# A change to a kernel

A Trainium2 kernel in raw Bass. Each change is traced through the code before it is run; then its result is given, and at the end why.

## The inputs

From the reference program:

~~~python
D_MODEL = 2048
BATCH = 1
SEQ = 256
DEPTH = 1
MLA_HEADS = 8
QK_NOPE = 128
QK_ROPE = 64
V_HEAD = 128
Q_LORA = 512
KV_LORA = 512
ROPE_THETA = 10000.0
SWA_Q_HEADS = 16
SWA_KV_HEADS = 2
SWA_GROUP = SWA_Q_HEADS // SWA_KV_HEADS
SWA_HEAD_DIM = 64
WINDOW = 128
BLOCK = 128
REL_BUCKETS = 32
REL_MAX_DIST = 128
MLP_HIDDEN = 4 * D_MODEL
EPS = 1e-6
MLA_WIDTH = MLA_HEADS * V_HEAD
SWA_WIDTH = SWA_Q_HEADS * SWA_HEAD_DIM
MIX_WIDTH = MLA_WIDTH + SWA_WIDTH
SWA_KV_WIDTH = SWA_KV_HEADS * SWA_HEAD_DIM
IN_WIDTH = Q_LORA + KV_LORA + QK_ROPE + SWA_WIDTH + 2 * SWA_KV_WIDTH
IN_SPLIT_POINTS = (
    Q_LORA,
    Q_LORA + KV_LORA,
    Q_LORA + KV_LORA + QK_ROPE,
    Q_LORA + KV_LORA + QK_ROPE + SWA_WIDTH,
    Q_LORA + KV_LORA + QK_ROPE + SWA_WIDTH + SWA_KV_WIDTH,
)
N_MEM = 256
D_MIX = D_MODEL
D_DELTA = D_MIX // 2
D_CONV = D_MIX - D_DELTA
DN_HEADS = 8
DN_HEAD_DIM = D_DELTA // DN_HEADS
DN_CONV_W = 4
DN_CHUNK = 64
CF_CONV_W = 31
XA_HEADS = 4
def setup_inputs(seed=0):
    out = dict(first_inputs(seed))
    for name, value in second_inputs(seed + 1).items():
        if name != "x":
            out[name + "_2"] = value
    return out
def setup_inputs(seed=0):
    import zlib
    import numpy as np
    out = dict(_drawn_inputs(seed))
    spreads = {}
    factors = {'q_a_norm': 6.762,
     'kv_a_norm': 4.733,
     'sinks': 5.742,
     'norm_mix_g_2': 3.559,
     'dn_norm_g_2': 8.0,
     'cf_dw_b_2': 3.141,
     'cf_ln_g_2': 19.651,
     'cf_ln_b_2': 19.602,
     'norm_xa_g_2': 8.0,
     'norm_mem_g_2': 8.0,
     'norm_mlp_g_2': 12.626,
     'norm_final_g_2': 8.004}
    for name, (base, spread) in spreads.items():
        noise = np.random.default_rng([zlib.crc32(name.encode()), seed]).standard_normal(out[name].shape)
        drawn = base * np.exp(spread * noise) if base else spread * noise
        out[name] = __import__('jax').numpy.asarray(drawn.astype(out[name].dtype))
    for name, factor in factors.items():
        out[name] = (out[name] * factor).astype(out[name].dtype)
    return out
~~~

## The kernel

This version passes the check below. Parts that the changes do not touch are left out, as marked.

~~~python
from contextlib import ExitStack
import numpy as np
import concourse.bass as bass
from concourse import mybir
P = 128
F32 = mybir.dt.float32
F32R = mybir.dt.float32r
BF16 = mybir.dt.bfloat16
I32 = mybir.dt.int32
ALU = mybir.AluOpType
ACT = mybir.ActivationFunctionType
AX = mybir.AxisListType.X
ADD, SUB, MUL, MAX, MIN = ALU.add, ALU.subtract, ALU.mult, ALU.max, ALU.min
# ... lines 14 to 28 left out
def constants():
# ... lines 30 to 33 left out
    parts = [
# ... lines 35 to 38 left out
        ("le", (i <= j) * 1.0),
        ("gt", (i > j) * 1.0),
# ... lines 41 to 49 left out
    at, cols = 0, []
# ... lines 51 to 55 left out
class Waits:
    def __init__(self, engine):
        self.engine, self.passed = engine, {}
    def wait_ge(self, name, sem, value):
        if self.passed.get(name, 0) < value:
            self.passed[name] = value
            self.engine.wait_ge(sem, value)
# ... lines 63 to 68 left out
class Marks:
    def __init__(self, counted=None, sems=None):
        self.counted, self.sems = counted, sems
        self.count, self.value, self.emptied = {}, {}, {}
    def up(self, sig, *key, by=1, frees=None):
        n = self.count[sig] = self.count.get(sig, 0) + by
        self.value[(sig, *key)] = n
        for use in () if frees is None else frees if isinstance(frees, (list, tuple)) else (frees,):
            self.emptied.setdefault(use.n, {})[sig] = n
        return (self.sems and self.sems[sig]), by
    def note(self, sig, *key):
        self.value[(sig, *key)] = self.count[sig]
    def empties(self, use, sig):
        self.emptied.setdefault(use.n, {})[sig] = self.count[sig]
    def dma(self, sig, *key):
        return self.up(sig, *key, by=16)
    def at(self, sig, *key):
        if self.counted is None:
            return sig, None, 0
        return sig, self.sems[sig], self.counted.value[(sig, *key)]
# ... lines 89 to 96 left out
        self.bank, self.n, self.before = bank, n, before
# ... lines 98 to 108 left out
class Memory:
    def __init__(self, nc, A, out):
        base = -(-nc.sbuf_base // 64) * 64
        at = [base]
# ... lines 113 to 141 left out
        def arena(name, shape, off, dt=F32):
            return place(name, shape, dt, ar0 + off)[0]
# ... lines 144 to 157 left out
        self.PF = inht("PF", [P, 2 + 256], 29824)
        self.WARM = inht("WARM", [P, 384], 0)
        self.PC = arena("PC", [P, 2, 1024], 0)
        self.PS = arena("PS", [P, 2, 1344], 8192)
        self.BIAS = arena("BIAS", [P, 16, 2, P], 18944)
        self.CT = arena("CT", [P, 2, 8, 256], 35328, F32R)
        self.KD = arena("KD", [P, 2, 2, 2, 64], 51712)
        self.KRT = arena("KRT", [P, 256], 53760)
# ... lines 166 to 171 stand in the diff
        self.ND = inht("ND", [P, 2, P], 28800)
        self.Q = inht("Q", [P, 2, 1536], 0)
        self.KV = inht("KV", [P, 2, 2048], 12288)
        self.QST = inh("QST", [P, 8, 256], 0)
        self.KTD = inh("KTD", [P, 2, 256], 8192)
        self.PTS = [[inh(f"PTS0{i}", [P, 2, 3, P], 10240 + 3072 * i) for i in range(2)],
                    [arena("PTS10", [P, 2, 3, P], 68096), inht("PTS11", [P, 2, 3, P], 28672)]]
        self.S = arena("S", [P, 2, 2, 2, 2, P], 59904)
        self.HB = []
        for i, o in enumerate((0, 6144, 12288, 18432, 24576, 59904)):
# ... lines 182 to 230 left out
    def cst(self, name):
        a, b = CONST_COLS[name]
        return self.CST[:, a:b]
    def bank(self, use):
        return self.ps[use.bank][:, :]
# ... lines 236 to 247 left out
    def turned(self, nm, part, kt):
# ... lines 249 to 261 left out
    def proj(self, ci, tb, c0, w):
        return self.PC[:, tb, c0:c0 + w] if ci < 2 else self.PS[:, tb, c0 - 1024:c0 - 1024 + w]
# ... lines 264 to 298 left out
    def bank(self):
        i, before = self.empty.pop(0)
        self.uses += 1
        return Use(i, self.uses, before)
# ... lines 303 to 311 left out
        i, before = self.sums[gs][tb]
# ... lines 313 to 422 left out
def plan_all(A):
# ... lines 424 to 499 left out
    def gen_swa():
# ... lines 501 to 518 left out
        p.now("swa")
# ... lines 520 to 528 left out
        for hg in (par, par + 2):
# ... lines 530 to 564 left out
    def gen_mla(h):
        u = h % 6
        hq = (0, 0, 1, 1, 1, 2, 2, 2)[h]
        while (not p.had("swa") or not p.had("kv", h // 2) or not p.had("rope", hq)
# ... lines 569 to 609 left out
    p.until(("swa",))
# ... lines 611 to 620 left out
    def mlp(tag, norm, ev_last, by_block=None):
        def turn(u, e, ci):
# ... lines 623 to 630 left out
        def ev_up(e):
            def evict(ci, own, i):
# ... lines 633 to 635 left out
                p.bg.append(turn(u, e, ci))
# ... lines 637 to 914 left out
        for tb in range(2):
# ... lines 916 to 920 left out
def rows_sig(key, kt):
# ... lines 922 to 928 left out
    if key == "w_out":
        if kt < 8:
            return f"mla{kt % 6}.v", "y", kt
        return f"swa{(kt - 8) // 2 % 2}.v", "y", (kt - 8) // 2
# ... lines 933 to 959 left out
def tensor_program(pe, on, m, M, plan):
    up, at, freed = M.up, M.at, M.freed
    ident = m.cst("ident")
# ... lines 963 to 984 left out
    def half(x):
# ... lines 986 to 1002 left out
        M.note("gemm.t", "end", x.key)
# ... lines 1004 to 1017 left out
    def half_turned(x):
        XX = m.HT if x.key[:2] == "m1" else m.XT
        for n in range(4):
# ... lines 1021 to 1036 left out
            if n == 3:
                M.note("gemm.t", x.i)
        M.note("gemm.t", "end", x.key)
# ... lines 1040 to 1042 left out
        for tb in range(2):
# ... lines 1044 to 1072 left out
    def onehot_turn(k, b0, b1):
        on.wait_ge(*at("bias.v", "onehot", k))
        on.wait_ge(*at("prep.v", "idb"))
        for g2, b in enumerate((b0, b1)):
# ... lines 1077 to 1083 left out
            t.then_inc(*up("bias.t", "turn", k, g2))
    @named
    def bias(k, g2, b):
        bk = m.bank(b)
        on.wait_ge(*at("bias.a", "turned", k, g2))
# ... lines 1089 to 1102 left out
        for tb in range(2):
# ... lines 1104 to 1106 left out
    def swa_keys(b):
        bk = m.bank(b)
        on.wait_ge(*at("swa.v", "keys"))
# ... lines 1110 to 1115 left out
        t.then_inc(*up("swa.t", "keys"))
    @named
    def swa_queries(pr, b):
# ... lines 1119 to 1124 left out
        for i in range(2):
            for tb in range(2):
                c = 64 + 128 * (2 * pr + i)
                t = pe.transpose(bk[:, i * 256 + tb * P:i * 256 + (tb + 1) * P], m.PS[:, tb, c:c + 128], ident)
        t.then_inc(*up("swa.t", "queries", pr))
    @named
    def swa_scores(par, hg, odd, b0, b1):
        k0, k1 = m.bank(b0), m.bank(b1)
        g = hg // 2
        on.wait_ge(*at("swa.a", "keys"))
        for s in freed(b0) + freed(b1):
            on.wait_ge(*s)
        for i in range(2):
            pb, tile = odd * 64, 2 * hg + i
            on.wait_ge(*at("swa.a", "queries", tile // 2))
# ... lines 1140 to 1145 left out
        t.then_inc(*up(f"swa{par}.t", "scores", hg, odd))
    @named
    def swa_turn(par, hg, *bs):
        sb = m.S[:, par, :, :, :, :]
        on.wait_ge(*at(f"swa{par}.v", "divided", hg))
        for tb, b in enumerate(bs):
            for s in freed(b):
                on.wait_ge(*s)
            for i in range(4):
                t = pe.transpose(m.bank(b)[:, i * P:(i + 1) * P], sb[:, i % 2, i // 2, tb, :], ident)
            t.then_inc(*up(f"swa{par}.t", "turn", hg, tb))
# ... lines 1157 to 1162 stand in the diff
            on.wait_ge(*s)
# ... lines 1164 to 1173 stand in the diff
        st, bk = f"mla{h % 6}", m.bank(b0)
        for s in freed(b0):
            on.wait_ge(*s)
        for c in q_tile(h):
            on.wait_ge(*at("evq.a", c))
            on.wait_ge(*at("evq.v", c))
        for tb in range(2):
            pe.transpose(bk[:, tb * P:(tb + 1) * P], m.Q[:, tb, 192 * h:192 * h + 128], ident)
        on.wait_ge(*at("rope.v", hq))
        for tb in range(2):
            t = pe.transpose(bk[:, 256 + tb * P:256 + (tb + 1) * P], m.Q[:, tb, 192 * h + 64:192 * h + 192], ident)
        t.then_inc(*up(st + ".t", "queries", h))
        bk = m.bank(b1)
        on.wait_ge(*at("evkv.a", h // 2))
        on.wait_ge(*at("evkv.v", h // 2))
        for s in freed(b1):
            on.wait_ge(*s)
        for tb in range(2):
# ... lines 1192 to 1195 left out
        st, bk, B = f"mla{h % 6}", m.bank(b), m.HB[h % 6]
# ... lines 1197 to 1207 left out
        st, bk = f"mla{h % 6}", m.bank(b)
# ... lines 1209 to 1215 left out
    def mla_value(h, b):
        st, bk, B = f"mla{h % 6}", m.bank(b), m.HB[h % 6]
# ... lines 1218 to 1220 left out
        v0, v1 = (m.KV[:, tb, 256 * h + 128:256 * h + 256] for tb in range(2))
        pe.matmul(bk[:, 0:256], v0, B["PT"][:, 0:256], stop=False, start=True)
        pe.matmul(bk[:, 128:256], v1, B["PT"][:, 256:384], start=False, stop=True).then_inc(*up(st + ".t", "value", h))
    @named
    def gate_turn(c, *bs):
        on.wait_ge(*at("mix.v", "gated", c))
        for pr, b in enumerate(bs):
# ... lines 1228 to 1236 left out
    def qkv_turn(kind, c, n, *bs):
        on.wait_ge(*at("mix.a", 4 + n))
        on.wait_ge(*at("mix.v", 4 + n))
        for pr, b in enumerate(bs):
# ... lines 1241 to 1247 left out
            t.then_inc(*up("qkv.t", "turn", n, pr))
    @named
    def v_turn(c, n, *bs):
        on.wait_ge(*at("qkv.v", "mul", n))
        for tb, b in enumerate(bs):
# ... lines 1253 to 1258 left out
    def qk_sum(n, *bs):
        qe = m.QE[n % 2][:, :, :].rearrange("p c t -> p (c t)")
        on.wait_ge(*at("qkv.a", "square", n))
        for pr, b in enumerate(bs):
            for s in freed(b):
                on.wait_ge(*s)
            pe.matmul(m.bank(b), m.cst("ones"), qe[:, pr * 512:(pr + 1) * 512],
                      start=True, stop=True).then_inc(*up("qkv.t", "sum", n, pr))
    @named
    def gates_sum(b):
# ... lines 1269 to 1272 left out
        for i in range(2):
            t = pe.matmul(bk[:, 8 * i:8 * i + 8], m.cst("le"), gv[:, i, :], start=True, stop=True)
        t.then_inc(*up("gates.t", "sum"))
    @named
    def cln_mean(b):
        for s in freed(b):
            on.wait_ge(*s)
        for c in range(8):
            on.wait_ge(*at("cconv.v", "added", 58 + c // 4))
            t = pe.matmul(m.bank(b)[:, 0:256], m.cst("mean"), m.AC[:, c, :], start=c == 0, stop=c == 7)
        t.then_inc(*up("cln.t", "mean"))
    @named
    def cln_var(b):
# ... lines 1286 to 1288 left out
        for c in range(8):
            t = pe.matmul(m.bank(b)[:, 0:256], m.cst("mean"), m.LNA[:, c, :], start=c == 0, stop=c == 7)
# ... lines 1291 to 1294 left out
    def d_steps(b, *bs):
        on.wait_ge(*at("delta.v", "decay", b))
        for hb, use in enumerate(bs):
            for s in freed(use):
                on.wait_ge(*s)
            pe.matmul(m.bank(use), m.cst("ones"), MI[:, 4 * hb:4 * hb + 4, :].rearrange("p h c -> p (h c)"),
# ... lines 1301 to 1303 left out
    def d_rows(b, *bs):
        on.wait_ge(*at("delta.v", "beta", b))
        for hb, use in enumerate(bs):
            for s in freed(use):
                on.wait_ge(*s)
            pe.matmul(m.bank(use), m.cst("ones"), MI[:, 4 * hb:4 * hb + 4, :].rearrange("p h c -> p (h c)"),
# ... lines 1310 to 1312 left out
    def d_pairs(b, hb, b0, b1, b2):
# ... lines 1314 to 1316 left out
        for s in freed(b0):
            on.wait_ge(*s)
        for i in range(4):
            k = m.KTn[:, 4 * hb + i, lo:hi]
            t = pe.matmul(m.bank(b0)[:, i * P:(i + 1) * P], k, k, start=True, stop=True)
# ... lines 1322 to 1324 left out
        for s in freed(b1):
            on.wait_ge(*s)
        for i in range(4):
            h = 4 * hb + i
            t = pe.matmul(m.bank(b1)[:, i * P:(i + 1) * P], m.KTn[:, h, lo:hi], m.QTn[:, h, lo:hi],
# ... lines 1330 to 1336 left out
    def turn_inverse(b, li, bs):
        for hb, use in enumerate(bs):
# ... lines 1339 to 1343 left out
            t.then_inc(*up("delta.t", "turn", b, li, hb))
# ... lines 1345 to 1351 left out
    def d_left(b, li, *bs):
        on.wait_ge(*at("delta.v", "level", b, li))
        for hb, use in enumerate(bs):
            on.wait_ge(*at("delta.a", "turned", b, li - 1, hb))
# ... lines 1356 to 1363 left out
    def d_right(b, li, *bs):
        for hb, use in enumerate(bs):
# ... lines 1366 to 1374 left out
    def d_seen(*bs):
        for hb, use in enumerate(bs):
# ... lines 1377 to 1385 left out
    def d_new(b, *bs):
        on.wait_ge(*at("delta.v", "vb", b))
        for hb, use in enumerate(bs):
# ... lines 1389 to 1427 left out
        for tb in range(2):
# ... lines 1429 to 1445 left out
    def x_turn(h, *bs):
# ... lines 1447 to 1449 left out
        for pr, b in enumerate(bs):
# ... lines 1451 to 1466 left out
        for tb in range(2):
# ... lines 1468 to 1482 left out
    def x_value(h, *bs):
        on.wait_ge(*at("xattn.a", "probs", h))
        on.wait_ge(*at("ld_vx"))
        for pr, b in enumerate(bs):
# ... lines 1487 to 1493 left out
            t.then_inc(*up("xattn.t", "value", h, pr))
# ... lines 1495 to 1497 left out
def scalar_program(act, on, m, M, plan):
    up, at, last, freed, dma = M.up, M.at, M.last, M.freed, M.dma
# ... lines 1500 to 1511 left out
    def rsqrt(sig, rs, ss, lv, scale):
        act.activation(lv, ss, ACT.Ln, scale=scale, bias=m.cst("eps")).then_inc(*up(sig))
# ... lines 1514 to 1524 left out
    def split_first(kk):
# ... lines 1526 to 1528 left out
        act.activation(m.WH[:, 0, cs], m.Wt[:, 0, cs], ACT.Copy).then_inc(*up("wsplit.a", 0, kk))
    @named
    def split(i, w):
# ... lines 1532 to 1535 left out
        act.activation(m.WH[:, i % NR, 0:2 * w], m.Wt[:, slot % NW, h * 2 * w:(h + 1) * 2 * w], ACT.Copy).then_inc(
            *up("wsplit.a", i))
    @named
    def norm_turn(nm, c, pr, b):
# ... lines 1540 to 1544 left out
        for kt in (k0, k0 + 1):
            act.activation(m.turned(nm, 0, kt), bk[:, (kt - k0) * 256:(kt - k0 + 1) * 256], ACT.Copy,
                           scale=m.g1(GAIN[nm], kt)).then_inc(*up(nm + ".a", "high", kt))
        M.empties(b, nm + ".a")
    @named
    def norm_rows(nm, c):
        for tb in range(2):
            on.wait_ge(*at("evlm1.v", c, tb))
            square_sum(nm + ".a", m.h_chunk(tb, c), m.small2(nm + ".sums1", 4)[:, tb, c:c + 1])
            M.note(nm + ".a", "row", c, tb)
    @named
    def norm_squares(nm, c):
        n = CHUNKS[nm]
        for tb in range(2):
# ... lines 1559 to 1561 left out
        M.note(nm + ".a", "squares")
    @named
    def norm_scale(nm):
# ... lines 1565 to 1567 left out
        if nm == "lnmix":
            on.wait_ge(*at(nm + ".v", "sum1"))
            rsqrt(nm + ".a", r1, ss, lv, scale)
            M.note(nm + ".a", "r1")
        on.wait_ge(*at(nm + ".v", "sum"))
        rsqrt(nm + ".a", rs, ss, lv, scale)
        M.note(nm + ".a", "rs")
# ... lines 1575 to 1583 left out
    def onehot_turn(k, *bs):
        if k:
            on.wait_ge(*at("bias.t", "bias", k - 1, 1))
        for g2, b in enumerate(bs):
            on.wait_ge(*at("bias.t", "turn", k, g2))
            act.activation(m.OHT[:, g2, :], m.bank(b).bitcast(BF16), ACT.Copy).then_inc(
                *up("bias.a", "turned", k, g2, frees=b))
    @named
    def bias(k, g2, b):
# ... lines 1593 to 1597 left out
        act.activation(m.BIAS[:, :, blk, k0:k0 + 32].rearrange("p h k -> p k h"),
                       m.bank(b).rearrange("p (k h) -> p k h", h=16), ACT.Copy).then_inc(
            *up("bias.a", "end", frees=b))
    @named
    def ev_win(ci, c0, w, acc, i):
        on.wait_ge(*at("gemm.t", i))
        on.wait_ge(*at("ln1.v", "scale"))
        act.activation(m.proj(ci, 0, c0, w), m.bank(acc[0])[:, 0:w], ACT.Copy, scale=m.small("ln1.rs", 2)[:, 0:1]
                       ).then_inc(*up("evwin.a", ci, frees=acc[0]))
    @named
    def swa_keys(b):
        on.wait_ge(*at("swa.t", "keys"))
        on.wait_ge(*at("ln1.v", "done", 15))
        on.wait_ge(*at("ln1.a", "squares"))
        act.activation(m.KTD[:, :, :].rearrange("p g t -> p (g t)"), m.bank(b), ACT.Copy).then_inc(
            *up("swa.a", "keys", frees=b))
    @named
    def swa_queries(pr, b):
        on.wait_ge(*at("swa.t", "queries", pr))
        act.activation(m.QST[:, 2 * pr:2 * pr + 2, :].rearrange("p a t -> p (a t)"), m.bank(b), ACT.Copy).then_inc(
            *up("swa.a", "queries", pr, frees=b))
# ... lines 1619 to 1626 left out
    def swa_scores(par, hg, odd, b0, b1):
        st = f"swa{par}"
        on.wait_ge(*at(st + ".t", "scores", hg, odd))
        swa_spare()
        if hg >= 2:
            on.wait_ge(*at(st + ".t", "turn", hg - 2, 1))
        act.activation(m.S[:, par, odd, :, :, :].rearrange("p i b k -> p (i b k)"), m.bank(b0), ACT.Copy).then_inc(
            *up(st + ".a", "scores", hg, odd, frees=b0))
    @named
    def swa_exp(par, hg, part):
        st = f"swa{par}"
        mx, ms, es, sums = (m.small(f"{st}.{n}", 8) for n in ("mx", "ms", "es", "sum"))
        v = m.S[:, par, :, :, :, :].rearrange("p o i b k -> p (o i b) k")
        on.wait_ge(*at(st + ".v", "shift", hg))
        if part == 0:
            act.activation(es, ms, ACT.Exp).then_inc(*up(st + ".a"))
        for i in range(4 * part, 4 * part + 4):
            act.activation(v[:, i, :], v[:, i, :], ACT.Exp, bias=mx[:, i:i + 1], accum_out=sums[:, i:i + 1]).then_inc(
                *up(st + ".a", "exp", hg))
# ... lines 1646 to 1659 stand in the diff
    def swa_value(par, hg, b):
        st, kt = f"swa{par}", 8 + 2 * hg
        on.wait_ge(*at(st + ".t", "value", hg))
        on.wait_ge(*at(*last_use_of_win()))
        high(st + ".a", ("y", hg), flat(m.XT[:, 0, kt:kt + 2, :]), m.bank(b))
    @named
    def ev_tok(key, c0, w, acc, i):
        kind, c = key[:-1], int(key[-1])
# ... lines 1668 to 1673 left out
        act.activation(dst[:, 0, c0:c0 + w], m.bank(acc[0])[:, 0:w], ACT.Copy, scale=m.small(nm + ".rs", 2)[:, 0:1]
                       ).then_inc(*up(f"ev{kind}.a", c, frees=acc[0]))
    def mla_free(h):
# ... lines 1677 to 1681 left out
        if h >= 6:
            on.wait_ge(*at(f"mla{h % 6}.t", "value", h - 6))
    @named
    def mla_turn(h, hq, b0, b1):
        st, bk, B = f"mla{h % 6}", m.bank(b0), m.HB[h % 6]
        on.wait_ge(*at(st + ".t", "queries", h))
        mla_free(h)
        act.activation(B["QQ"][:, :], bk, ACT.Copy).then_inc(*up(st + ".a", "queries", h, frees=b0))
    @named
    def mla_exp(h):
        st, pp = f"mla{h % 6}", m.HB[h % 6]["PP"]
# ... lines 1693 to 1699 left out
    def mla_probs(h, b):
        st = f"mla{h % 6}"
        on.wait_ge(*at(st + ".t", "probs", h))
        act.activation(m.HB[h % 6]["PT"][:, :], m.bank(b)[:, 0:384], ACT.Copy).then_inc(
            *up(st + ".a", "probs", h, frees=b))
    @named
    def mla_value(h, b):
        st = f"mla{h % 6}"
        on.wait_ge(*at(st + ".t", "value", h))
# ... lines 1709 to 1711 left out
    def ev_up(tag, n, e, ci, own, i):
        for j in range(4):
# ... lines 1714 to 1716 left out
            act.activation(m.XL[tag][:, n % 2, j, :], m.bank(own[j])[:, 256:512], ACT.Copy).then_inc(
# ... lines 1718 to 1729 left out
    def sig_log(sig, o):
# ... lines 1731 to 1733 left out
        act.activation(o, o, ACT.Ln, bias=m.cst("ones")[:, 0:1]).then_inc(*up(sig))
    @named
    def ev_mix(ci, c0, w, acc, i):
# ... lines 1737 to 1744 left out
        if ci < 2:
            act.activation(m.GA[:, 0, ci * 512:(ci + 1) * 512], o, ACT.Copy, scale=rs).then_inc(*up("mix.a", ci))
        elif ci < 4:
            if ci == 3:
                on.wait_ge(*at("mix.v", "gated", 0))
            act.activation(m.GE[:, 0, :], o, ACT.Copy, scale=rs).then_inc(*up("mix.a", ci))
        elif ci < 10:
            on.wait_ge(*(at("mix.t", "gated", 1, 1) if ci == 4 else at("qkv.t", "turn", ci - 5, 1)))
            act.activation(m.QB[:, 0, :], o, ACT.Copy, scale=rs).then_inc(*up("mix.a", ci))
        else:
            on.wait_ge(*at("qkv.t", "turn", 5, 1))
            on.wait_ge(*at("qkv.v", "tap", 5))
            act.activation(m.ZZ[:, 0, z0:z0 + wz], o[:, 0:wz], ACT.Copy, scale=rs).then_inc(*up("mix.a", ci))
            if wz < w:
                act.activation(m.BA[:, 0, :], o[:, wz:w], ACT.Copy, scale=rs).then_inc(*up("mix.a", "gates"))
        M.empties(acc[0], "mix.a")
# ... lines 1761 to 1768 left out
    def gate_log(c):
        sig_log("mix.a", m.QE2[:, :, :])
        M.note("mix.a", "log", c)
# ... lines 1772 to 1776 left out
    def gate_turn(c, *bs):
        on.wait_ge(*at("mix.v", "pad"))
        for pr, b in enumerate(bs):
            ct = 4 * c + 2 * pr
            on.wait_ge(*at("mix.t", "gated", c, pr))
            act.activation(m.CP[:, ct:ct + 2, 30:286], m.bank(b).rearrange("p (c t) -> p c t", c=2), ACT.Copy).then_inc(
                *up("mix.a", "turned", c, pr, frees=b))
    @named
    def conv_tap(k, j, g):
        on.wait_ge(*at("mix.a", "turned", 1, 1))
# ... lines 1787 to 1789 left out
        for i in range(4):
            w = 8 * j + 4 * g + i
            act.activation(m.PRD[k % 2][:, i, :], m.CP[:, 4 * g + i, j:j + 256], ACT.Copy, scale=m.CFW[:, w:w + 1]
                           ).then_inc(*up("cconv.a", k))
    @named
    def qkv_turn(kind, c, n, *bs):
        on.wait_ge(*at("mix.v", "pad2"))
        for pr, b in enumerate(bs):
            on.wait_ge(*at("qkv.t", "turn", n, pr))
            if n:
                on.wait_ge(*at("qkv.v", "tap", n - 1))
            act.activation(m.QC[:, 2 * pr:2 * pr + 2, 3:259], m.bank(b).rearrange("p (c t) -> p c t", c=2), ACT.Copy
                           ).then_inc(*up("qkv.a", "turned", n, frees=b))
    @named
    def qkv_tap(kind, c, n, j):
        if j:
            return
        on.wait_ge(*at("qkv.a", "turned", n))
# ... lines 1808 to 1811 left out
        for i in range(4):
            w = "qkv".index(kind) * 8 + 4 * c + i
            act.activation(m.QA[n % 2][:, i, :], m.QC[:, i, 0:256], ACT.Copy, scale=m.DNW[:, w:w + 1]).then_inc(
                *up("qkv.a", "tap", n, i))
    @named
    def qkv_abs(n):
# ... lines 1818 to 1824 left out
        M.note("qkv.a", "abs", n)
    @named
    def qkv_log(n):
# ... lines 1828 to 1831 left out
        act.activation(qe, qe, ACT.Ln, bias=m.cst("ones")[:, 0:1]).then_inc(*up("qkv.a", "log", n))
# ... lines 1833 to 1838 left out
    def v_turn(c, n, *bs):
# ... lines 1840 to 1844 left out
        for tb, b in enumerate(bs):
            on.wait_ge(*at("qkv.t", "v", c, tb))
            act.activation(m.VT[:, tb, 4 * c:4 * c + 4, :].rearrange("p h d -> p (h d)"), m.bank(b), ACT.Copy).then_inc(
# ... lines 1848 to 1854 left out
    def qk_sum(n, *bs):
        qe = flat(m.QE[n % 2][:, :, :])
        for pr, b in enumerate(bs):
            on.wait_ge(*at("qkv.t", "sum", n, pr))
            act.activation(qe[:, pr * 512:(pr + 1) * 512], m.bank(b), ACT.Ln, bias=m.cst("eps")).then_inc(
# ... lines 1860 to 1866 left out
    def gates_exp():
# ... lines 1868 to 1873 left out
        act.activation(nx, nx, ACT.Ln, bias=m.cst("ones")[:, 0:1]).then_inc(*up("gates.a", "nx"))
# ... lines 1875 to 1897 left out
    def cln_log(g4):
# ... lines 1899 to 1902 left out
        act.activation(m.LNA[:, cs, :], m.LNA[:, cs, :], ACT.Ln, bias=m.cst("ones")[:, 0:1]).then_inc(
# ... lines 1904 to 1913 left out
    def cln_high():
        for c in range(2):
            on.wait_ge(*at("cln.v", "mul", c))
            xs_free()
            act.activation(m.HT[:, 0, 8 + 4 * c:12 + 4 * c, :], m.LNA[:, 4 * c:4 * c + 4, :], ACT.Copy).then_inc(
                *up("cln.a", "high", c))
    @named
    def ev_spill(name, ci, c0, w, acc, i):
# ... lines 1922 to 1927 left out
        act.activation(m.KVS[:, 0, :], m.bank(acc[0]), ACT.Copy, scale=m.small("lnmem.rs", 2)[:, 0:1]).then_inc(
# ... lines 1929 to 1946 left out
    def d_pairs(b, hb, b0, b1, b2):
# ... lines 1948 to 1952 left out
        act.activation(heads((KB0, KB1)[b], hb), m.bank(b2), ACT.Copy).then_inc(*up("delta.a", "kb", b, hb, frees=b2))
    def turn_inverse(b, li, bs):
        if li == 0 and b:
            on.wait_ge(*at("out0.v", "sum"))
        for hb, use in enumerate(bs):
            on.wait_ge(*at("delta.t", "turn", b, li, hb))
            if li:
                on.wait_ge(*at("delta.a", "left", b, li, 1))
            act.activation(heads(MI, hb), m.bank(use), ACT.Copy).then_inc(
                *up("delta.a", "turned", b, li, hb, frees=use))
# ... lines 1963 to 1969 left out
    def d_left(b, li, *bs):
        if li > 1:
            on.wait_ge(*at("delta.t", "right", b, li - 1, 1))
        for hb, use in enumerate(bs):
            on.wait_ge(*at("delta.t", "left", b, li, hb))
            act.activation(heads(m.E0, hb), m.bank(use), ACT.Copy).then_inc(*up("delta.a", "left", b, li, hb, frees=use))
    @named
    def d_new(b, *bs):
        on.wait_ge(*at("delta.t", "left", b, 5, 1))
        for hb, use in enumerate(bs):
            on.wait_ge(*at("delta.t", "new", b, hb))
            act.activation(heads(DT, hb), m.bank(use), ACT.Copy).then_inc(*up("delta.a", "new", b, hb, frees=use))
    @named
    def d_out(b, *bs):
        for hb in range(2):
            on.wait_ge(*at("delta.t", "out", b, hb))
            act.activation(m.VT[:, b, 4 * hb:4 * hb + 4, :].rearrange("p h c -> p (h c)"), m.bank(bs[2 * hb]), ACT.Copy
                           ).then_inc(*up("delta.a", "out", b, hb, frees=bs[2 * hb]))
            if b == 0:
                on.wait_ge(*at("delta.t", "state", b, hb))
                act.activation(m.QTn[:, 4 * hb:4 * hb + 4, 0:P],
                               m.bank(bs[2 * hb + 1]).rearrange("p (h c) -> p h c", h=4), ACT.Copy).then_inc(
# ... lines 1992 to 2003 left out
    def o_rsqrt(b):
# ... lines 2005 to 2007 left out
        M.note(f"out{b}.a", "rs")
    @named
    def o_turn(pr, b):
        on.wait_ge(*at("turn_o.t", pr))
        xs_free()
        act.activation(flat(m.HT[:, 0, 2 * pr:2 * pr + 2, :]), m.bank(b), ACT.Copy, scale=m.COL2[:, 2:3]).then_inc(
# ... lines 2014 to 2026 left out
    def z_log(b, i):
# ... lines 2028 to 2031 left out
        act.activation(o, o, ACT.Ln, bias=m.cst("ones")[:, 0:1]).then_inc(*up("silu_z.a", "log", b, i))
# ... lines 2033 to 2041 left out
    def xk_turn(pr, b):
# ... lines 2043 to 2046 left out
        act.activation(flat(m.XKT[:, 2 * pr:2 * pr + 2, :]), m.bank(b), ACT.Copy).then_inc(
            *up("xattn.a", "keys", pr, frees=b))
    @named
    def ev_xq(ci, acc, i):
# ... lines 2051 to 2055 left out
        act.activation(m.QX[:, ci % 2, 0, :], m.bank(acc[0]), ACT.Copy, scale=m.small("lnxa.rs", 2)[:, 0:1]).then_inc(
            *up("xattn.a", "evict", ci, frees=acc[0]))
    def x_free(h):
        if h >= 2:
            on.wait_ge(*at("xattn.t", "value", h - 2, 1))
# ... lines 2061 to 2063 left out
    def x_turn(h, *bs):
        for pr, b in enumerate(bs):
            on.wait_ge(*at("xattn.t", "queries", h, pr))
            x_free(h)
            act.activation(flat(m.QXT[:, h % 2, 2 * pr:2 * pr + 2, :]), m.bank(b), ACT.Copy).then_inc(
                *up("xattn.a", "queries", h, pr, frees=b))
    @named
    def x_exp(h, b):
# ... lines 2072 to 2074 left out
        for tb in range(2):
# ... lines 2076 to 2078 left out
        M.empties(b, "xattn.a")
    @named
    def x_probs(h, b):
        on.wait_ge(*at("xattn.t", "probs", h))
        x_free(h)
        act.activation(m.PXT[:, h % 2, :, :].rearrange("p m t -> p (m t)"), m.bank(b), ACT.Copy).then_inc(
            *up("xattn.a", "probs", h, frees=b))
    @named
    def x_value(h, *bs):
        on.wait_ge(*at("gemm.t", "end", "w_out_2"))
        for pr, b in enumerate(bs):
            kt = 4 * h + 2 * pr
            on.wait_ge(*at("xattn.t", "value", h, pr))
            high("xattn.a", ("y", kt // 2), flat(m.HT[:, 0, kt:kt + 2, :]), m.bank(b))
    @named
    def ev_last(ci, c0, w, tb, acc, i):
        on.wait_ge(*at("last.v", "sum", ci, tb))
        square_sum("last.a", m.H[:, tb, c0:c0 + w], m.small2("last.sums", 4)[:, tb, ci:ci + 1])
        M.note("last.a", "squares", tb)
    @named
    def finish(tb):
# ... lines 2100 to 2102 left out
        M.note("last.a", "rs", tb)
        on.wait_ge(*at("last.v", "rs", tb))
        for c in (1, 3) if tb == 0 else (3,):
            d = m.FO[:, tb, c * 512:(c + 1) * 512]
            on.wait_ge(*at("last.v", "gain", c, tb))
            act.activation(d, d, ACT.Copy, scale=rs).then_inc(*up("last.a", "out", tb, c))
# ... lines 2109 to 2117 left out
def vector_program(dve, on, m, M, plan):
    up, at, last = M.up, M.at, M.last
# ... lines 2120 to 2141 left out
    def split_first(kk):
# ... lines 2143 to 2146 left out
        dve.tensor_tensor(m.WL[:, 0, cs], m.Wt[:, 0, cs], m.WH[:, 0, cs].bitcast(F32), SUB).then_inc(
            *up("wsplit.v", 0, kk))
    @named
    def split(i, w):
# ... lines 2151 to 2155 left out
        dve.tensor_tensor(m.WL[:, i % NR, 0:2 * w], m.Wt[:, slot % NW, h * 2 * w:(h + 1) * 2 * w],
                          m.WH[:, i % NR, 0:2 * w].bitcast(F32), SUB).then_inc(*up("wsplit.v", i))
    @named
    def norm_turn(nm, c, pr, b):
# ... lines 2160 to 2164 left out
        for kt in (k0, k0 + 1):
            dve.scalar_tensor_tensor(m.turned(nm, 1, kt), bk[:, (kt - k0) * 256:(kt - k0 + 1) * 256],
                                     m.g1(GAIN[nm], kt), m.turned(nm, 0, kt).bitcast(F32), MUL, SUB).then_inc(
# ... lines 2168 to 2170 left out
        for tb in range(2):
# ... lines 2172 to 2177 left out
    def norm_scale(nm):
# ... lines 2179 to 2199 left out
        M.note(sig, "scale")
# ... lines 2201 to 2208 left out
    def bias_parts():
# ... lines 2210 to 2213 left out
        dve.tensor_copy(m.IDB[:, :], m.cst("ident")).then_inc(*up("prep.v", "idb"))
# ... lines 2215 to 2221 left out
        dve.tensor_tensor(m.RB1[:, 0, :], m.RBP[:, :], m.RBB[:, 0, :], SUB).then_inc(*up("prep.v"))
    @named
    def bias_rest(b):
# ... lines 2225 to 2227 left out
        dve.tensor_tensor(m.RB1[:, 1, :], m.RB1[:, 0, :], m.RBB[:, 1, :], SUB).then_inc(*up("prep.v"))
# ... lines 2229 to 2235 left out
    def distance():
# ... lines 2237 to 2243 left out
        dve.copy_predicated(ND[:, 1, :], m.cst("ge").bitcast(I32), TMP[:, 0, :]).then_inc(*up("bias.v"))
# ... lines 2245 to 2247 left out
    def above(k):
        blk, hf = divmod(k, 2)
        nd = m.ND[:, blk, hf * 64:hf * 64 + 64].unsqueeze(2).to_broadcast([P, 64, 33])
        thr = m.cst("bounds").unsqueeze(1).to_broadcast([P, 64, 33])
# ... lines 2252 to 2254 left out
    def onehot(k):
        on.wait_ge(*at("bias.v", "above", k))
        if k:
            on.wait_ge(*at("bias.t", "turn", k - 1, 1))
        dve.tensor_tensor(m.OH[:, :, :], m.CC[:, :, 0:32], m.CC[:, :, 1:33], SUB).then_inc(*up("bias.v", "onehot", k))
    @named
    def bias(k, g2, b):
# ... lines 2262 to 2266 left out
        dve.tensor_tensor(m.BIAS[:, :, 0, k0:k0 + 32].rearrange("p h k -> p k h"),
                          m.bank(b).rearrange("p (k h) -> p k h", h=16),
                          m.cst("negq")[:, k0:k0 + 32].unsqueeze(2).to_broadcast([P, 32, 16]), ADD).then_inc(
# ... lines 2270 to 2273 left out
    def angle_steps():
# ... lines 2275 to 2278 left out
        for tb in range(2):
            dve.tensor_scalar(ang[:, tb, :], m.cst("inv"), m.PF[:, tb:tb + 1], None, MUL).then_inc(*up(sig))
# ... lines 2281 to 2283 left out
        dve.tensor_scalar(turns, turns, MAGIC, None, SUB).then_inc(*up(sig))
# ... lines 2285 to 2287 left out
        dve.tensor_scalar(big, big, MAGIC, 4096.0, SUB, MUL).then_inc(*up(sig))
        on.wait_ge(*last(sig))
        dve.tensor_tensor(small, turns, big, SUB).then_inc(*up(sig, "steps"))
# ... lines 2291 to 2314 left out
    def rope_halves(c):
        if c == "k":
            v, nh, o = m.PS[:, :, 0:64].unsqueeze(2), 1, 0
# ... lines 2318 to 2323 left out
    def rope_products(c):
        nh, x1, x2, t = rope_halves(c)
        cos, sin = (m.CS[:, i, :, :].unsqueeze(2).to_broadcast([P, 2, nh, 32]) for i in range(2))
# ... lines 2327 to 2340 left out
    def rope_sums(c):
        nh, x1, x2, t = rope_halves(c)
        on.wait_ge(*at("rope.v", "products", c))
        if c == "k":
            x1, x2 = (m.KZ[:, :, o:o + 32].unsqueeze(2) for o in (64, 96))
        dve.tensor_tensor(x1, t[0], t[1], SUB).then_inc(*up("rope.v"))
        dve.tensor_tensor(x2, t[2], t[3], ADD).then_inc(*up("rope.v", c))
    @named
    def krope_turn(b):
        on.wait_ge(*at("rope.t", "k"))
        dve.tensor_copy(m.KRT[:, :], m.bank(b)[:, 0:256]).then_inc(*up("rope.v", "kt", frees=b))
    @named
    def swa_keys(b):
        on.wait_ge(*at("evwin.a", 4))
        on.wait_ge(*at("evwin.v", 4))
        for tb in range(2):
# ... lines 2357 to 2362 stand in the diff
        on.wait_ge(*at("ld_late"))
        for odd in range(2):
            dve.tensor_copy(SINK2.rearrange("p (g o i) -> p g o i", o=2, i=2)[:, :, odd, :],
                            m.SINK[:, :].rearrange("p (g i o) -> p g i o", i=2, o=2)[:, :, :, odd]).then_inc(
                *up("swa.v", "sinks"))
    def swa_rows(par):
        return m.S[:, par, :, :, :, :].rearrange("p o i b k -> p (o i b) k")
    def swa_spare():
# ... lines 2371 to 2374 left out
    def swa_masked(par, hg, odd, b1):
        st, sb = f"swa{par}", m.S[:, par, odd, :, :, :]
# ... lines 2377 to 2379 left out
        dve.copy_predicated(sb[:, :, 1, :], m.cst("ge").bitcast(I32).unsqueeze(1).to_broadcast([P, 2, P]),
                            m.bank(b1)[:, 0:256].rearrange("p (h k) -> p h k", h=2)).then_inc(*up(st + ".v", frees=b1))
# ... lines 2382 to 2387 left out
    def swa_largest(par, hg, odd):
        st, mx = f"swa{par}", m.small(f"swa{par}.mx", 8)
# ... lines 2390 to 2393 left out
    def swa_shift(par, hg):
        st = f"swa{par}"
        mx, ms = m.small(st + ".mx", 8), m.small(st + ".ms", 8)
        sk = SINK2[:, 4 * hg:4 * hg + 4].unsqueeze(2).to_broadcast([P, 4, 2])
        m3 = mx.rearrange("p (h b) -> p h b", b=2)
        on.wait_ge(*at(st + ".v", "largest", hg, 1))
        on.wait_ge(*at("swa.v", "sinks"))
        dve.tensor_tensor(m3, m3, sk, MAX).then_inc(*up(st + ".v"))
        on.wait_ge(*last(st + ".v"))
        dve.tensor_tensor(ms.rearrange("p (h b) -> p h b", b=2), sk, m3, SUB).then_inc(*up(st + ".v"))
        dve.tensor_scalar(mx, mx, -1.0, None, MUL).then_inc(*up(st + ".v", "shift", hg))
    @named
    def swa_divide(par, hg):
        st, v = f"swa{par}", swa_rows(par)
        es, sums, rd = (m.small(f"{st}.{n}", 8) for n in ("es", "sum", "rd"))
        on.wait_ge(*at(st + ".a", "exp", hg))
        dve.tensor_tensor(sums, sums, es, ADD).then_inc(*up(st + ".v"))
        on.wait_ge(*last(st + ".v"))
        dve.reciprocal(rd, sums).then_inc(*up(st + ".v"))
        on.wait_ge(*last(st + ".v"))
        dve.tensor_tensor(v, v, rd.unsqueeze(2).to_broadcast([P, 8, P]), MUL).then_inc(*up(st + ".v", "divided", hg))
# ... lines 2415 to 2429 stand in the diff
        on.wait_ge(*at(st + ".a", "y", hg))
        on.wait_ge(*at(*last_use_of_win()))
        dve.tensor_tensor(flat(m.XT[:, 1, kt:kt + 2, :]), m.bank(b), flat(m.XT[:, 0, kt:kt + 2, :]).bitcast(F32), SUB
                          ).then_inc(*up(st + ".v", "y", hg, frees=b))
    @named
    def ev_tok(key, c0, w, acc, i):
        kind, c = key[:-1], int(key[-1])
        nm, dst = ("ln_c0", m.Q) if kind == "q" else ("ln_c1", m.KV)
# ... lines 2438 to 2444 left out
    def mla_free(h):
# ... lines 2446 to 2450 left out
        if h >= 6:
            on.wait_ge(*at(f"mla{h % 6}.t", "value", h - 6))
    @named
    def mla_turn(h, hq, b0, b1):
        st = f"mla{h % 6}"
        on.wait_ge(*at(st + ".t", "keys", h))
        mla_free(h)
        dve.tensor_copy(m.HB[h % 6]["KN"][:, :], m.bank(b1)[:, 0:256]).then_inc(*up(st + ".v", "keys", h, frees=b1))
    @named
    def mla_scores(h, b):
        st, bk, pp = f"mla{h % 6}", m.bank(b), m.HB[h % 6]["PP"]
# ... lines 2462 to 2465 left out
        dve.scalar_tensor_tensor(pp[:, 0:128], bk[:, 0:128], sc, m.cst("negq"), MUL, ADD).then_inc(*up(st + ".v"))
# ... lines 2467 to 2475 left out
        st, pp = f"mla{h % 6}", m.HB[h % 6]["PP"]
# ... lines 2477 to 2483 left out
    def mla_value(h, b):
        st = f"mla{h % 6}"
        on.wait_ge(*at(st + ".a", "y", h))
        on.wait_ge(*at(*last_use_of_win()))
        dve.tensor_tensor(m.XT[:, 1, h, :], m.bank(b)[:, 0:256], m.XT[:, 0, h, :].bitcast(F32), SUB).then_inc(
# ... lines 2489 to 2491 left out
        for tb in range(2):
# ... lines 2493 to 2526 left out
    def hid_low(tag, u, e, ci):
        for pr in range(2):
# ... lines 2529 to 2532 left out
            dve.tensor_tensor(m.hidden_pair(tag, 1, e % 2, k), flat(m.U2[tag][:, u, 2 * pr:2 * pr + 2, :]),
                              m.hidden_pair(tag, 0, e % 2, k).bitcast(F32), SUB).then_inc(
# ... lines 2535 to 2544 left out
    def ev_mix(ci, c0, w, acc, i):
# ... lines 2546 to 2559 left out
        elif ci < 10:
            on.wait_ge(*(at("mix.t", "gated", 1, 1) if ci == 4 else at("qkv.t", "turn", ci - 5, 1)))
            dve.tensor_scalar(m.QB[:, 1, :], o, rs, None, MUL).then_inc(*up("mix.v", ci))
        else:
            on.wait_ge(*at("qkv.t", "turn", 5, 1))
# ... lines 2565 to 2568 left out
        M.empties(acc[1], "mix.v")
    @named
    def gate_min(c):
        on.wait_ge(*at("mix.a", "log", c))
        dve.scalar_tensor_tensor(m.QE2[:, :, :], m.GE[:, :, :], 0.0, m.QE2[:, :, :], MIN, SUB).then_inc(
# ... lines 2574 to 2581 left out
    def conv_first():
        cb = GCOL["cf_dw_b_2"]
        on.wait_ge(*at("mix.a", "turned", 1, 1))
# ... lines 2585 to 2598 left out
    def qkv_tap(kind, c, n, j):
# ... lines 2600 to 2607 left out
        if j == 3:
            M.note("qkv.v", "tap", n)
    @named
    def qkv_min(n):
        on.wait_ge(*at("qkv.a", "log", n))
        dve.scalar_tensor_tensor(qkv_exps(n), flat(m.QA[n % 2][:, :, :]), 0.0, qkv_exps(n), MIN, SUB).then_inc(
# ... lines 2614 to 2620 left out
    def qk_scale(kind, c, n):
# ... lines 2622 to 2626 left out
        M.note("qkv.v", kind, c)
    @named
    def gates_in():
# ... lines 2630 to 2634 left out
        dve.tensor_tensor(x, m.BA[:, :, 8:16], m.ALOG[:, 8:16].unsqueeze(1).to_broadcast([P, 2, 8]), ADD).then_inc(
# ... lines 2636 to 2641 left out
    def gates_beta():
# ... lines 2643 to 2651 left out
        dve.scalar_tensor_tensor(gv, x, -1.0, gl[:, 0:1, :].to_broadcast([P, 2, 8]), MUL, MUL).then_inc(
# ... lines 2653 to 2663 left out
    def center(g4, b):
        cs = slice(4 * g4, 4 * g4 + 4)
        mean = m.bank(b)[:, 0:256].unsqueeze(1).to_broadcast([P, 4, 256])
        on.wait_ge(*at("cln.t", "mean"))
        dve.tensor_tensor(m.AC[:, cs, :], m.AC[:, cs, :], mean, SUB).then_inc(*up("cln.v", "centered", g4, frees=b))
# ... lines 2669 to 2688 left out
    def cln_scale(g4):
# ... lines 2690 to 2692 left out
        dve.tensor_tensor(m.LNA[:, cs, :], m.AC[:, cs, :], m.LNR[:, :].unsqueeze(1).to_broadcast([P, 4, 256]), MUL
# ... lines 2694 to 2701 left out
    def cln_min(g4):
        cs = slice(4 * g4, 4 * g4 + 4)
        on.wait_ge(*at("cln.a", "log", g4))
        dve.scalar_tensor_tensor(m.LNA[:, cs, :], m.AC[:, cs, :], 0.0, m.LNA[:, cs, :], MIN, SUB).then_inc(
# ... lines 2706 to 2712 left out
    def cln_low():
        for c in range(2):
            on.wait_ge(*at("cln.a", "high", c))
            xs_free()
            dve.tensor_tensor(m.HT[:, 1, 8 + 4 * c:12 + 4 * c, :], m.LNA[:, 4 * c:4 * c + 4, :],
                              m.HT[:, 0, 8 + 4 * c:12 + 4 * c, :].bitcast(F32), SUB).then_inc(*up("cln.v", "low", c))
# ... lines 2719 to 2736 left out
    def bc(v, n=8):
        return v.unsqueeze(2).to_broadcast([P, n, P])
    def mk(name, n=8):
        return m.cst(name).unsqueeze(1).to_broadcast([P, n, P])
# ... lines 2741 to 2753 left out
    def decay(b):
        dve.tensor_tensor(MI[:, :, :], bc(gv[:, b, :]), mk("le"), MUL).then_inc(*up("delta.v", "decay", b))
# ... lines 2756 to 2760 left out
    def d_steps(b, *bs):
        for hb, use in enumerate(bs):
# ... lines 2763 to 2765 left out
            dve.tensor_tensor(DT[:, hs, :], h3(m.bank(use)), bc(gc[:, b, hs], 4), SUB).then_inc(
                *up("delta.v", "steps", b, frees=use))
    @named
    def d_beta(b):
        on.wait_ge(*at("delta.t", "steps", b, 1))
        dve.tensor_tensor(MI[:, :, :], bc(be[:, b, :]), mk("ident"), MUL).then_inc(*up("delta.v", "beta", b))
        on.wait_ge(*at("delta.v", "steps", b))
        dve.tensor_tensor(DT[:, :, :], DT[:, :, :], mk("negt"), ADD).then_inc(*up("delta.v", "masked", b))
    @named
    def d_rows(b, *bs):
        for hb, use in enumerate(bs):
# ... lines 2777 to 2783 left out
    def d_pairs(b, hb, b0, b1, b2):
# ... lines 2785 to 2787 left out
        dve.tensor_tensor(AT[:, hs, :], AT[:, hs, :], h3(m.bank(b0)), MUL).then_inc(*up("delta.v", "pairs", b, frees=b0))
        on.wait_ge(*at("delta.t", "qk", b, hb))
        on.wait_ge(*at("delta.a", "exp", b))
        dve.tensor_tensor(QK[:, hs, :], DT[:, hs, :], h3(m.bank(b1)), MUL).then_inc(
            *up("delta.v", "qk", b, hb, frees=b1))
    @named
    def d_lev1(b):
        delta_prev(b)
        on.wait_ge(*at("delta.v", "pairs", b))
        dve.tensor_tensor(BT[:, :, :], AT[:, :, :], mk("lev1"), MUL).then_inc(*up("delta.v", "level", b, 0))
        if b == 0:
            dve.tensor_copy(dl.unsqueeze(2), DT[:, :, P - 1:P]).then_inc(*up("delta.v", "dl"))
    @named
    def d_first(b):
        on.wait_ge(*at("delta.v", "level", b, 0))
        for hb in range(2):
            hs = slice(4 * hb, 4 * hb + 4)
            dve.tensor_tensor(MT[:, hs, :], mk("ident", 4), BT[:, hs, :], SUB).then_inc(*up("delta.v", "right", b, 0, hb))
    @named
    def d_lev2(b, *bs):
# ... lines 2808 to 2810 left out
        dve.tensor_tensor(DT[:, :, :], AT[:, :, :], mk("lev2"), MUL).then_inc(*up("delta.v", "level", b, 1))
    @named
    def d_left(b, li, *bs):
        if li + 1 < len(LEVELS):
            on.wait_ge(*(at("delta.v", "right", b, 0, 1) if li == 1 else at("delta.t", "left", b, li - 1, 1)))
            dve.tensor_tensor(bts[(li + 1) % 2][:, :, :], AT[:, :, :], mk(f"lev{LEVELS[li + 1]}"), MUL).then_inc(
                *up("delta.v", "level", b, li + 1))
    @named
    def d_right(b, li, *bs):
        for hb, use in enumerate(bs):
# ... lines 2821 to 2823 left out
            dve.tensor_tensor(MT[:, hs, :], MT[:, hs, :], h3(m.bank(use)), SUB).then_inc(
# ... lines 2825 to 2837 left out
    def d_seen(*bs):
        for hb, use in enumerate(bs):
# ... lines 2840 to 2851 left out
    def d_state(*bs):
        for hb, use in enumerate(bs):
# ... lines 2854 to 2880 left out
    def o_turn(pr, b):
# ... lines 2882 to 2884 left out
        dve.scalar_tensor_tensor(lo, m.bank(b), m.COL2[:, 2:3], hi.bitcast(F32), MUL, SUB).then_inc(
            *up("turn_o.v", "done", pr, frees=b))
    @named
    def z_min(b, i):
        o = m.ZT[:, i, :]
        on.wait_ge(*at("silu_z.a", "log", b, i))
        dve.scalar_tensor_tensor(o, m.Z[i][:, b, :], 0.0, o, MIN, SUB).then_inc(*up("silu_z.v", "min", b, i))
# ... lines 2892 to 2926 left out
        for tb in range(2):
# ... lines 2928 to 2965 left out
    at, dma = M.at, M.dma
# ... lines 2967 to 3064 left out
def build(nc, A, out):
# ... lines 3066 to 3071 left out
    with ExitStack() as ctx:
        sems = {n: ctx.enter_context(nc.semaphore(n.replace(".", "_"))) for n in counted.count}
        M = Marks(counted, sems)
# ... lines 3075 to 3102 left out
~~~

## The check

Each version is built for the chip and then run in the instruction-level simulator with its race detector on. The run must end, and the outputs must be finite and agree with the reference within bounds. A version can fail by a data race, a semaphore race, a deadlock, NaN or inf, wrong values, a read of memory that it has not written, or a refusal by the build. The simulator fills memory that was never written with NaN and refuses most reads of bytes that still belong to an earlier tile.

## Change 1, to the kernel above

~~~diff
--- before.py
+++ after.py
@@ -166,6 +166,7 @@
         self.RT = arena("RT", [P, 4, 256], 54784)
         self.TMP = arena("TMP", [P, 2, P], 58880)
         self.KZ = arena("KZ", [P, 2, P], 58880)
+        self.DV = arena("DV", [P, 2, 64], 71680)
         self.CC = inht("CC", [P, 64, 33], 16384, BF16)
         self.OH = inht("OH", [P, 64, 32], 20608, BF16)
         self.OHT = inht("OHT", [P, 2, 1024], 24704, BF16)
@@ -1157,6 +1158,7 @@
     @named
     def swa_value(par, hg, b):
         bk, g = m.bank(b), hg // 2
+        on.wait_ge(*at("swa.v", "values"))
         on.wait_ge(*at(f"swa{par}.a", "turned", hg))
         on.wait_ge(*at(f"swa{par}.v", "turned", hg))
         for s in freed(b):
@@ -1164,10 +1166,10 @@
         for i in range(4):
             pb = ((4 * hg + i) % 2) * 64
             o = bk[pb:pb + 64, (i // 2) * 256:(i // 2) * 256 + 256]
-            v0, v1 = (m.PS[:, tb, 1216 + 64 * g:1280 + 64 * g] for tb in range(2))
+            v0 = m.PS[:, 0, 1216 + 64 * g:1280 + 64 * g]
             pt = m.PTS[par][i // 2]
             pe.matmul(o, v0, pt[:, i % 2, 0:2, :].rearrange("p a q -> p (a q)"), stop=False, start=True)
-            t = pe.matmul(o[:, 128:256], v1, pt[:, i % 2, 2, :], start=False, stop=True)
+            t = pe.matmul(o[:, 128:256], m.DV[:, g, :], pt[:, i % 2, 2, :], start=False, stop=True)
         t.then_inc(*up(f"swa{par}.t", "value", hg))
     @named
     def mla_turn(h, hq, b0, b1):
@@ -1646,14 +1648,14 @@
     @named
     def swa_turn(par, hg, b0, b1):
         st = f"swa{par}"
-        on.wait_ge(*at(st + ".t", "turn", hg, 0))
         if hg >= 2:
             on.wait_ge(*at(st + ".t", "value", hg - 2))
-        for i in range(2):
-            act.activation(m.PTS[par][i][:, :, 0, :],
-                           m.bank(b0)[:, 256 * i:256 * i + 256].rearrange("p (h q) -> p h q", h=2), ACT.Copy).then_inc(
-                *up(st + ".a", "turned", hg))
-        M.empties(b0, st + ".a")
+        for tb, b in enumerate((b0, b1)):
+            on.wait_ge(*at(st + ".t", "turn", hg, tb))
+            for i in range(2):
+                act.activation(m.PTS[par][i][:, :, tb, :],
+                               m.bank(b)[:, 256 * i:256 * i + 256].rearrange("p (h q) -> p h q", h=2), ACT.Copy
+                               ).then_inc(*up(st + ".a", "turned", hg, frees=b))
     def high(sig, key, out, b):
         act.activation(out, b, ACT.Copy).then_inc(*up(sig, *key))
     @named
@@ -2357,6 +2359,8 @@
             for g in range(2):
                 src = m.PS[:, tb, 1088 + 64 * g:1152 + 64 * g].unsqueeze(1).to_broadcast([P, 2, 64])
                 dve.tensor_copy(m.KD[:, tb, g, :, :], src).then_inc(*up("swa.v", "keys"))
+        v0, v1 = (m.PS[:, tb, 1216:1344].rearrange("p (g d) -> p g d", g=2) for tb in range(2))
+        dve.tensor_tensor(m.DV[:, :, :], v1, v0, SUB).then_inc(*up("swa.v", "values"))
     SINK2 = m.small("sink2", 16)
     @named
     def swa_sinks():
@@ -2415,15 +2419,12 @@
     @named
     def swa_turn(par, hg, b0, b1):
         st = f"swa{par}"
-        on.wait_ge(*at(st + ".t", "turn", hg, 1))
-        if hg >= 2:
-            on.wait_ge(*at(st + ".t", "value", hg - 2))
+        on.wait_ge(*at(st + ".a", "turned", hg))
         swa_spare()
         for i in range(2):
-            bv = m.bank(b1)[:, 256 * i:256 * i + 256].rearrange("p (h q) -> p h q", h=2)
-            for j, mk in ((1, "gt"), (2, "le")):
-                dve.tensor_tensor(m.PTS[par][i][:, :, j, :], bv, m.cst(mk).unsqueeze(1).to_broadcast([P, 2, P]), MUL
-                                  ).then_inc(*up(st + ".v", "turned", hg, frees=b1))
+            pt = m.PTS[par][i]
+            dve.tensor_tensor(pt[:, :, 2, :], pt[:, :, 1, :], m.cst("le").unsqueeze(1).to_broadcast([P, 2, P]), MUL
+                              ).then_inc(*up(st + ".v", "turned", hg))
     @named
     def swa_value(par, hg, b):
         st, kt = f"swa{par}", 8 + 2 * hg
~~~

### Trace

1. Hunks in order.
- Memory: adds `DV`, fp32 [P, 2, 64], 512 bytes at arena offset 71680.
- PE `swa_value`: a new wait on `swa.v` "values". The third-slot matmul takes `m.DV[:, g, :]` instead of PS row block 1.
- ACT `swa_turn`: now evicts both banks, b0 into slot 0 and b1 into slot 1, four increments of `swa{par}.a` with `frees=b`.
- DVE `swa_keys`: one more instruction, DV = v1 - v0, incrementing `swa.v`.
- DVE `swa_turn`: waits on ACT's "turned", then makes slot 2 = slot 1 times "le", two increments instead of four. It no longer reads b1 or frees it.

2. Is the arithmetic equal? Before, slot 1 held packed*gt and slot 2 packed*le, and the second 128 output columns were v0·(P·gt) + v1·(P·le). Now slot 1 holds the whole P, so the columns are v0·P + (v1-v0)·(P·le). The constants are `(i <= j) * 1.0` and `(i > j) * 1.0`, exact complements, so the sums match apart from fp32 rounding. The packed tile is complete: `swa_masked` merges the second bank into `sb[:, :, 1, :]` with "ge", and WINDOW = BLOCK = 128, so every column is a live key. The first 128 output columns use slot 0 with v0, as before.

3. Are the slices right? PS starts at projection column 1024, and PS columns 1216:1344 are projection columns 2240:2368, the last 128 of IN_WIDTH = 512+512+64+1024+256 = 2368. Split as (g d), g=0 is 1216:1280 and g=1 is 1280:1344, which is what `1216 + 64 * g` names. `DV[:, g, :]` is [128, 64], so the output stays 64 partitions at pb. For hg=0 and 1, g=0; for hg=3, g=1.

4. Who wrote v0 and v1 before the subtraction? `swa_keys` on DVE opens with `on.wait_ge(*at("evwin.a", 4))` and the same for `evwin.v`. ACT's `ev_win` writes `m.proj(ci, 0, ...)`; the DVE half is left out, but the existing KD copies read columns 1088:1216 for both tb under those waits. With the 512-wide chunks suggested by `ci < 2` for the first 1024 columns, chunk 4 covers 2048:2368, keys and values alike. The same-engine read is behind a real semaphore, which matters because the Trainium skill's VectorE page says its DRAIN does not make a read-after-write safe.

5. Counts on `swa.v`: the KD copies give 1, 2, 3, 4, with "keys" at 4; "values" becomes 5. SINK copies come later in the code, and their values are derived by `M.up`, so no constant is left stale. PE waits for 5. A later DVE increment cannot stand in for the fifth, since VectorE is strict FIFO and these increments ride on its instructions. DV is therefore visible before its first matmul.

6. PE waits in `swa_value`: "turned" of `swa{par}.a` is recorded after the fourth ACT increment, because each `up` overwrites the same key. "turned" of `.v` is recorded after the second DVE one. Slots 0 and 1 are covered by the first wait, slot 2 by the second. Does DVE read slot 1 too early? `on.wait_ge(*at(st + ".a", "turned", hg))` names all four ACT writes, so no.

7. Removed waits. ACT's wait on turn 0 moved inside the loop and turn 1 was added: tb=0 waits for bank b0's transposes, tb=1 for b1's. While ACT reads b0, PE may still write b1, a different bank, so the PSUM collision rule is not met. DVE lost its wait on turn 1 and on value hg-2. At hg=0 neither the old nor new code waits for a value. At hg=2, ACT waits for value 0 before its first write, then increments; DVE writes slot 2 only after those increments. The old PE read of slot 2 at hg=0 is ordered before it through ACT. At hg=3 the chain runs through value 1 in the same way.

8. Did later DVE writes to S lean on the removed wait? The masked copy for hg+2 touches S[par]. DVE has passed ACT "turned" hg, and ACT had passed `at(st + ".t", "turn", hg, tb)` for tb=1, after the transposes read S. ACT's own `swa_scores` keeps its wait on turn hg-2, 1. The order survives.

9. Bank release: b1 was emptied by `.v`, now by `.a` with `frees=b`; b0's `M.empties` is replaced by the same argument. The last of the two increments per bank overwrites `emptied`, so each next user waits for both reads. No other reader of b1 remains in the new turn.

10. Deadlock? DVE turn hg needs ACT turn hg; ACT turn hg needs PE turns hg and value hg-2; value hg-2 needs DVE turn hg-2, an earlier item. No edge points forward while the engines follow one plan order.

11. ACT now writes slot 1, formerly DVE's. For PTS11 at 28672, slot 1 of head 0 is 29184:29696, over ND, and of head 1 is 30720:31232, touching the end of PF (29824:30856). ND's last `above` read precedes the last onehot, which PE's turn waited for, and ACT's "turned" eviction waited for PE. ACT also passes its `swa_spare()` in `swa_scores` before any turn. The body is left out, but slot 0 of both heads already spans the ND and PF bytes on ACT. For PTS00 and PTS01, ACT's `swa_keys` waits for `ln1.v` "done" 15 and the ln1 squares.

12. PSUM accumulation: i=0 opens with start=True over 256 columns, then adds into 128:256; i=2 reopens the bank on the same partitions only after i=0's group has closed. i=1 and i=3 use partitions 64 on. Unchanged. Operand legality: DVE's inputs are both SBUF at partition 0; shapes [P,2,P] and [P,2,64] agree; all fp32.

13. Place of DV: S is 59904:68096, PTS10 68096:71168, DV 71680:72192. None of the printed SWA-phase arena tensors overlaps it. Whether an unprinted tensor uses those bytes, and the arena's end, is left out. Reuse after SWA cannot be checked fully either, though mla waits for the plan's "swa".

14. Weighing: no fault follows from the printed lines. The riskiest new access is DVE's rewrite of slot 2 without its own wait on value hg-2, closed by ACT's `on.wait_ge(*at(st + ".t", "value", hg - 2))` ahead of the "turned" increments. The residual doubt is DV's bytes against unseen tensors. The forecast is a pass.

Verdict before the run: it passes the check (chance of passing: 82 in 100).

### Result

The version passed the check. It also gave the right result on a Trainium2 chip.

## Why change 1 passed

A near version failed with a data race:

~~~text
PsumBankConflict: PSUM bank conflict (core 0): DVE READ(ps7) and the earlier Activation READ(ps7) both use PSUM bank 7, partitions 0-31, and nothing orders them: the earlier instruction is Activation instruction #129 and engine DVE is only synchronized with Activation instructions through #125.
Prior Instruction I-1383 : ACT Activation out=[dt.float32@PTS01_97_set+128:[[768, 128], [384, 2], [1, 128]]] in=[dt.float32@ps7_set+256:[[512, 128], [1, 256]], 0, 1, 0] func=ActivationFunctionType.Copy  update:S[swa0_a]++1
[cut]
~~~

From that version to this one:

~~~diff
--- before.py
+++ after.py
@@ -2420,12 +2420,10 @@
     def swa_turn(par, hg, b0, b1):
         st = f"swa{par}"
-        on.wait_ge(*at(st + ".t", "turn", hg, 1))
-        if hg >= 2:
-            on.wait_ge(*at(st + ".t", "value", hg - 2))
+        on.wait_ge(*at(st + ".a", "turned", hg))
         swa_spare()
         for i in range(2):
-            bv = m.bank(b1)[:, 256 * i:256 * i + 256].rearrange("p (h q) -> p h q", h=2)
-            dve.tensor_tensor(m.PTS[par][i][:, :, 2, :], bv, m.cst("le").unsqueeze(1).to_broadcast([P, 2, P]), MUL
-                              ).then_inc(*up(st + ".v", "turned", hg, frees=b1))
+            pt = m.PTS[par][i]
+            dve.tensor_tensor(pt[:, :, 2, :], pt[:, :, 1, :], m.cst("le").unsqueeze(1).to_broadcast([P, 2, P]), MUL
+                              ).then_inc(*up(st + ".v", "turned", hg))
     @named
     def swa_value(par, hg, b):
~~~

ACT now copies bank b1 into slot 1 of `PTS`, so the danger is DVE's slot-2 work meeting that copy. Two facts keep it right. `on.wait_ge(*at(st + ".a", "turned", hg))` holds DVE until all four ACT copies of the turn are done. DVE's operand is then `pt[:, :, 1, :]` in SBUF, so it does not touch the bank.

The near version waited on PE's "turn" and on "value" hg-2, but not on ACT's "turned", then read `m.bank(b1)`. Its message names an ACT copy from ps7+256 into PTS01+128, which is tb=1, i=1, slot 1 of parity 0. DVE's read of ps7 was unordered with it: ACT #129 against synchronization through #125. The message does not print the DVE instruction; it is likely one of the two slot-2 products. Both engines only read, yet the Trainium skill's PSUM page counts reads against reads in one bank and quadrant as a collision. That rule, with the message, decides the near case.

The kernel before change 1 had DVE reading b1 too, but ACT's turn read only b0. The dropped "value" wait reaches DVE through ACT's own wait before its first copy. The algebra also holds: v0·P + (v1-v0)·(P·le) equals v0·(P·gt) + v1·(P·le) apart from rounding. The chip run also gave the right result.

The trace in hindsight. The forecast was right. Steps 6 and 9 decided it: DVE waits for four ACT increments, and no second reader of b1 remains. Step 7 closed the removed waits.

Step 11 is false in "slot 0 of both heads already spans the ND and PF bytes". In PTS11, slot 0 is 28672:29184 and 30208:30720, covering 384 of ND's 1024 bytes and 512 of PF's 1032.

Step 4 guessed the chunk widths. Steps 10, 11 and 13 leaned on left-out lines: the plan order, `swa_spare()` and unseen arena tensors. The pass settles the doubt over DV's bytes for the simulator's run; the chip run adds a right result.

To carry over. When a change moves a PSUM eviction to another engine, check that the old engine no longer reads that bank unordered with the new reader, since two reads of one bank and quadrant also collide; then check that its new wait covers the last copy and carries the order of every wait removed.
